# A change to a kernel

A Trainium2 kernel in raw Bass. Each change is traced through the code before it is run; then its result is given, and at the end why.

## The inputs

From the reference program:

~~~python
D_MODEL = 1024
BATCH = 1
SEQ = 512
DEPTH = 2
GRID_W = 64
CTX_LEN = 256
HEAD_DIM = 64
GQA_Q_HEADS = 8
GQA_KV_HEADS = 2
GQA_GROUP = GQA_Q_HEADS // GQA_KV_HEADS
DIFF_HEADS = 4
DIFF_V_DIM = 2 * HEAD_DIM
CONV_CH = 512
CONV_WIDTH = 31
D_FF = -(-8 * D_MODEL // (3 * 256)) * 256
Q_BLOCK = 128
ROPE_THETA = 10000.0
EPS = 1e-6
ATTN_SCALE = HEAD_DIM ** -0.5
GQA_Q_W = GQA_Q_HEADS * HEAD_DIM
GQA_KV_W = GQA_KV_HEADS * HEAD_DIM
DIFF_QK_W = DIFF_HEADS * 2 * HEAD_DIM
DIFF_V_W = DIFF_HEADS * DIFF_V_DIM
CONV_IN_W = 2 * CONV_CH
IN_WIDTHS = (GQA_Q_W, GQA_KV_W, GQA_KV_W, DIFF_QK_W, DIFF_QK_W, DIFF_V_W, CONV_IN_W)
D_IN = sum(IN_WIDTHS)
IN_OFFSETS = tuple(int(v) for v in np.cumsum(IN_WIDTHS)[:-1])
N_BRANCH = 3
kernel_name = "hybrid_gqa_diffattn_conformer_prefix_dit"
~~~

The reference program's inputs, by name, type and shape:

~~~text
x: float32 [1, 512, 1024]
c: float32 [1, 1024]
ctx: float32 [1, 256, 1024]
c_ctx: float32 [1024]
w_mod: float32 [2, 1024, 6144]
b_mod: float32 [2, 6144]
g_norm1: float32 [2, 1024]
w_in: float32 [2, 1024, 3328]
w_gate: float32 [2, 1024, 3072]
b_gate: float32 [2, 3072]
g_q_gqa: float32 [2, 64]
g_k_gqa: float32 [2, 64]
g_q_diff: float32 [2, 64]
g_k_diff: float32 [2, 64]
lambda_q1: float32 [2, 64]
lambda_k1: float32 [2, 64]
lambda_q2: float32 [2, 64]
lambda_k2: float32 [2, 64]
g_subln: float32 [2, 128]
w_dw: float32 [2, 31, 512]
b_dw: float32 [2, 512]
g_conv_ln: float32 [2, 512]
b_conv_ln: float32 [2, 512]
w_a: float32 [2, 512, 1024]
w_b: float32 [2, 512, 1024]
w_c: float32 [2, 512, 1024]
w_out: float32 [2, 1024, 1024]
g_norm2: float32 [2, 1024]
w_ffn_in: float32 [2, 1024, 5632]
w_ffn_out: float32 [2, 2816, 1024]
~~~

## The kernel

This version passes the check below. Parts that the changes do not touch are left out, as marked.

~~~python
from contextlib import ExitStack, contextmanager
import math
import numpy as np
import concourse.bass as bass
from concourse import mybir
F32 = mybir.dt.float32
F32R = mybir.dt.float32r
ALU = mybir.AluOpType
ACT = mybir.ActivationFunctionType
AX_X = mybir.AxisListType.X
P = 128
D = 1024
KC = D // P
DEPTH = 2
LAT, CTX = 512, 256
TOK = LAT + CTX
HEAD = 64
# ... lines 18 to 20 left out
CONV_CH, TAPS = 512, 31
CC = CONV_CH // P
# ... lines 23 to 36 left out
SLOTS, STAGES = 3, 2
MOD_GROUP = 256
MOD_GROUPS = 6 * D // MOD_GROUP
MOD_FIRST = 2 * D // MOD_GROUP
SH1, SC1, GT1, SH2, SC2, GT2 = range(6)
V_C = 0
V_BMOD = V_C + KC * 2
V_G = V_BMOD + DEPTH * 6 * KC * 2
V_BGATE = V_G + DEPTH * 2 * KC * 2
# ... lines 46 to 50 left out
V_LAM = V_BLN + DEPTH * CC
VECS = V_LAM + DEPTH * 4 * HEAD
K_COS, K_SIN, K_ONES, K_BLOCK, K_ID = 0, LAT, 2 * LAT, 2 * LAT + P, 2 * LAT + 2 * P
CONSTS = 2 * LAT + 3 * P
class Counts:
    def __init__(self, banks):
        self.n, self.loops, self.banks = {}, [], banks
    def at(self, name, off=0):
        v = self.n.get(name, 0) + off
        for i, per in self.loops:
            if per.get(name):
                v = i * per[name] + v
        return v
# ... lines 64 to 67 left out
    def repeat(self, eng, n, per):
        for i in range(n):
            before = dict(self.n)
            yield i
            for name in set(self.n) | set(per):
                moved = self.n.get(name, 0) - before.get(name, 0)
# ... lines 74 to 80 stand in the diff
            w += [KC * P, KC * P, KC * P, CC * P] * KC if l == 0 else [KC * P, CC * P] * KC
        w += [KC * P] * KC
        for g, (_, n) in enumerate(GROUPS):
            w += [KC * P] * ((4 if l == 0 and g < 2 else 2) * n)
            w += [n * P] * KC
    return w
# ... lines 87 to 90 left out
def build(nc, xT, vecs, consts, wdw, w_mod, w_in, w_gate, w_br, w_out, w_fi, w_fo, out):
    x_next = nc.dram_tensor("x_next", (P, KC, LAT), F32).ap()
    with ExitStack() as ctx:
        def sb(name, shape, dt):
            return ctx.enter_context(nc.sbuf_tensor(name, shape, dt))
        sems = {}
        def S(name):
# ... lines 98 to 103 stand in the diff
        WLO = sb("WLO", [P, SLOTS, KC * P], F32R)
        STG = sb("STG", [P, STAGES, KC * P], F32)
        X = sb("X", [P, KC, TOK], F32)
        M = sb("M", [P, KC * TOK], F32)
        U = sb("U", [P, CC * UW], F32)
        G = sb("G", [P, TOK], F32)
        T = sb("T", [P, TOK], F32)
        R = sb("R", [P, TOK], F32)
        V = sb("V", [P, V_LAM], F32)
        K = sb("K", [P, CONSTS], F32)
        WDW = sb("WDW", [P, DEPTH, CC, 4 * TAPS4], F32)
        MOD = sb("MOD", [P, DEPTH, 6, KC, 2], F32)
        A = sb("A", [P, DEPTH, 2, KC, 2], F32)
        SCX = sb("SCX", [P, 4 * KC + P - 4], F32R)
# ... lines 118 to 124 left out
        v4 = lambda t, o, a, b: t[:, o:o + a * b].rearrange("p (a b) -> p a b", b=b)
        cat = lambda t, k, n=TOK: v4(t, k * n, 1, n)[:, 0, :]
        QB = RB[:, 0:4 * TOK].rearrange("p (b s t) -> p b s t", b=2, s=2)
        KB = RB[:, 4 * TOK:8 * TOK].rearrange("p (b s t) -> p b s t", b=2, s=2)
        VB = RB[:, 8 * TOK:12 * TOK].rearrange("p (b s k d) -> p b s k d", b=2, s=2, k=6)
        PT = RB[:, 12 * TOK:16 * TOK].rearrange("p (s k q) -> p s k q", s=2, k=6)
        BR = RB[:, :].rearrange("p (s k t) -> p s k t", s=2, k=KC)
        MOD1 = MOD[:, :, :, :, :].rearrange("p l a k s -> p (l a k s)")
        MM = M[:, 0:KC * TOK].rearrange("p (k t) -> p k t", k=KC)
        PR = M[:, 0:4 * TOK].rearrange("p (n t) -> p n t", n=4)
        XG = M[:, 4 * TOK:6 * TOK].rearrange("p (n t) -> p n t", n=2)
# ... lines 136 to 144 stand in the diff
        ps = lambda n, w: ctx.enter_context(nc.psum_tensor(n, [P, w], F32))
        acc = [ps("acc0", 512), ps("acc1", 512)]
        aux = [ps("aux0", 512), ps("aux1", 512)]
        sco = [ps("sco0", 1024), ps("sco1", 1024)]
        def n_tok(l):
            return TOK if l == 0 else LAT
# ... lines 151 to 164 left out
        def attention_items(l):
            return [(j, i, q, k0) for j in range(HEADS) for i, (q, k0, _) in enumerate(qtiles(l))]
# ... lines 167 to 190 left out
        def per_merge(l, b):
            return with_mod(dict(tile=2, acc=2 * nr(l)), mod_here(l, b=b))
        def per_out(l):
            return dict(tile=2, acc=2 * nr(l))
        def per_ffn(l, g):
            return with_mod(dict(tile=2, acc=2 * nr(l), midh=nr(l), mid_chunks=1, mid_half=nr(l) - 1),
# ... lines 197 to 201 left out
        def conv_width(l):
            return UW - TAPS if l == 0 else LAT
# ... lines 204 to 208 left out
        XW = UW - TAPS
        X1 = X[:, :, :].rearrange("p k t -> p (k t)")
# ... lines 211 to 215 left out
        at = {}
# ... lines 217 to 220 left out
        def _(sp):
            c = Counts(banks)
            def tile(src, n):
                t = c.at("tile")
                s = t % STAGES
                if t >= STAGES:
# ... lines 227 to 243 stand in the diff
                for b in range(3):
                    for j in c.repeat(sp, KC, per_merge(l, b)):
                        if mod_here(l, b=b):
                            tile(w_mod[j + (MOD_FIRST + b * KC), 0], KC * P)
                        tile(w_gate[l, j + b * KC], KC * P)
                        if mod_here(l, b=b):
                            tile(w_mod[j + (MOD_FIRST + b * KC), 1], KC * P)
                        tile(w_br[l, j + b * KC], CC * P)
                    if b == 2:
                        sp.wait_ge(S("c_split"), CC * (l + 1))
                        if l == 0:
                            sp.dma_start(X[:, :, :], xT).then_inc(S("x"), 16)
                        else:
                            sp.dma_start(X[:, :, 0:LAT], x_next).then_inc(S("x"), 16)
                for j in c.repeat(sp, 4, per_out(l)):
                    for s in range(2):
                        tile(w_out[l, j * 2 + s], KC * P)
                for g, (k0, n) in enumerate(GROUPS):
                    for f in c.repeat(sp, n, per_ffn(l, g)):
                        for s in range(2):
                            if mod_here(l, g=g):
                                tile(w_mod[f + (MOD_GROUPS + (g + 1) * KC), s], KC * P)
                            tile(w_fi[l, f * 2 + (2 * k0 + s)], KC * P)
                    for j in c.repeat(sp, 4, per_out(l)):
                        for s in range(2):
                            tile(w_fo[l, j * 2 + s][:, k0 * P:(k0 + n) * P], n * P)
                sp.wait_ge(S("x_done"), l + 1)
                if l == 0:
                    sp.dma_start(x_next, X[:, :, 0:LAT]).then_inc(S("saved"), 16)
                    sp.wait_ge(S("saved"), 16)
                    sp.sem_inc(S("x_saved"), 1)
                else:
                    sp.dma_start(out, X[:, :, 0:LAT]).then_inc(S("stored"), 16)
                    sp.wait_ge(S("stored"), 16)
        @block.gpsimd
        def _(pool):
            c = Counts(banks)
            def split(n):
                t = c.at("tile")
                s, g = t % SLOTS, t % STAGES
                for h, (a, w) in enumerate(halves(n)):
                    pool.wait_ge(S("w_hi"), 2 * t + h + 1)
                    nc.gpsimd.tensor_tensor(WLO[:, s, a:a + w], STG[:, g, a:a + w], WHI[:, s, a:a + w].bitcast(F32),
                                            ALU.subtract).then_inc(S("w_split"), 1)
                c.step("tile")
            nc.gpsimd.memset(EC[:, 0:1], EPS).then_inc(S("ec"), 1)
            nc.gpsimd.memset(EC[:, 1:2], HEAD * EPS).then_inc(S("ec"), 1)
            nc.gpsimd.memset(EC[:, 2:3], 0.0).then_inc(S("ec"), 1)
            nc.gpsimd.memset(WDW[:, :, :, TAPS:4 * TAPS4], 0.0).then_inc(S("wdw_zero"), 1)
            nc.gpsimd.memset(SCX[:, :].bitcast(F32), 0.0).then_inc(S("scx_zero"), 1)
# ... lines 294 to 302 stand in the diff
                for b in range(3):
                    for _ in c.repeat(pool, KC, per_merge(l, b)):
                        for m in ([KC, KC, KC, CC] if mod_here(l, b=b) else [KC, CC]):
                            split(m * P)
                for _ in c.repeat(pool, 4, per_out(l)):
                    for s in range(2):
                        split(KC * P)
                for g, (k0, n) in enumerate(GROUPS):
                    for _ in c.repeat(pool, n, per_ffn(l, g)):
                        if mod_here(l, g=g):
                            split(KC * P)
                            split(KC * P)
                        for s in range(2):
                            split(KC * P)
                    for _ in c.repeat(pool, 4, per_out(l)):
                        for s in range(2):
                            split(n * P)
        @block.tensor
        def _(pe):
# ... lines 322 to 331 left out
            def close_acc(mm, b):
                mm.then_inc(S("acc_full"), 1)
# ... lines 334 to 341 left out
            def close_aux(mm):
                mm.then_inc(S("aux_full"), 1)
# ... lines 344 to 356 left out
            def tile(kn, moving, rngs, ready=None, between=None, name=None):
                s = c.at("tile") % SLOTS
                for n, (a, w) in enumerate(rngs):
                    dst = open_acc()
                    for k in range(kn):
                        if n == 0 and k in (0, kn // 2):
                            wait_half(k // (kn // 2))
                        if ready and n == 0:
                            pe.wait_ge(S(ready[0]), ready[1] + k + 1)
                        if between and n == len(rngs) - 1 and k == kn // 2:
                            between()
                        mm = product(dst[:, 0:w], WHI[:, s, k * P:(k + 1) * P], WLO[:, s, k * P:(k + 1) * P],
                                     moving[:, 0, k, a:a + w], moving[:, 1, k, a:a + w], k == 0, k == kn - 1)
                    at[name, n] = c.at("acc")
                    close_acc(mm, acc.index(dst))
                tile_end.append(("acc_full", c.at("acc") + 1))
                c.step("tile")
            def tile_chunks(name, rngs):
                s = c.at("tile") % SLOTS
                for n, (a, w) in enumerate(rngs):
                    dst = open_acc(0)
                    for k in range(KC):
                        if n == 0 and k in (0, KC // 2):
                            wait_half(k // (KC // 2))
                        mm = product(dst[:, 0:w], WHI[:, s, k * P:(k + 1) * P], WLO[:, s, k * P:(k + 1) * P],
# ... lines 382 to 389 left out
            def mod_half(q):
                if q == 0:
                    pe.wait_ge(S("mod_row"), c.at("mod") + 1)
                s = c.at("tile") % SLOTS
                for k in range(4):
                    if k % 2 == 0:
                        wait_half(k // 2)
                    for w in (WHI, WLO):
                        mm = nc.tensor.matmul(sco[0][:, 0:MOD_GROUP], SCX[:, 4 * (4 * q + k):4 * (4 * q + k) + P],
                                              w[:, s, k * MOD_GROUP:(k + 1) * MOD_GROUP],
                                              start=(q == k == 0 and w is WHI), stop=(q == 1 and k == 3 and w is WLO))
                mm.then_inc(S("mod_full"), 1)
                mod_halves.step("mod")
                tile_end.append(("mod_full", mod_halves.at("mod") + 1))
                c.step("tile")
                c.step("mod", q)
            def turn_mod():
                pe.wait_ge(S("mod_row"), c.at("mod") + 1)
                pe.wait_ge(S("mod_sum"), c.at("mod"))
                pe.sem_inc(S("pe_turn"), 1)
                for k in range(2):
                    t = nc.tensor.transpose(sco[1][:, 4 * k:4 * k + 4], MROW[:, k * P:(k + 1) * P], IDENT[0:4, 0:4])
                t.then_inc(S("mod_turned"), 1)
# ... lines 413 to 425 left out
            def scores(l, g, j, q, k0):
# ... lines 427 to 430 left out
                for a, w, o in ([(0, LAT, 0), (LAT, CTX, LAT)] if k0 == 0 else [(LAT, CTX, 0)]):
                    for n, (x, y) in enumerate(((0, 0), (0, 1), (1, 0))):
                        for m in range(2):
                            h = slice(m * HEAD, m * HEAD + HEAD)
                            mm = nc.tensor.matmul(sco[m][:, o:o + w], QB[h, j % 2, x, q:q + P], KB[h, kv, y, a:a + w],
                                                  start=n == 0, stop=n == 2)
                            if n == 2 and (k0 or a):
                                mm.then_inc(S(f"scored{m}"), 1)
                c.step("sc")
            def turn_probs(name, slot, k0):
                c.step("pn")
                pe.wait_ge(S("pn"), c.at("pn"))
                ks = list(range(k0, 6))
# ... lines 444 to 449 left out
            def weigh(name, j, k0, turned):
# ... lines 451 to 453 left out
                for k in range(k0, 6):
                    mm = product(dst[:, 0:256], VB[:, kv, 0, k, :], VB[:, kv, 1, k, :],
# ... lines 456 to 462 left out
            def attention(l):
# ... lines 464 to 469 left out
                def slot(j, s):
# ... lines 471 to 475 left out
                    uses = lambda t: [at[(l, j + 1, t), r] for r in range(len(dict(next_tiles(l, j + 1))[t]))]
                    if s == ends["q"] + 1:
                        head_sums(0, n, (l, j + 1, "qs"), uses("q"))
                    if j + 1 >= 4 and s == ends["k"] + 1:
                        head_sums(1, TOK, (l, j + 1, "ks"), uses("k"))
# ... lines 481 to 503 left out
                at["attention", l] = dict(c.n)
            def norm_sums(n, src):
                for a, w in halves(n):
                    dst = open_acc()
                    close_acc(nc.tensor.matmul(dst[:, 0:w], ONES, src[:, a:a + w], start=True, stop=True), acc.index(dst))
            def norm(l, k, n):
# ... lines 510 to 523 stand in the diff
                tile(KC, H, wide, ready=("h_ready", 2 * KC * l), name=(l, 0, "k"))
                tile(KC, H, slim, name=(l, 0, "q"), between=lambda: head_sums(1, TOK, (l, 0, "ks"), uses("k", wide)))
                tile(KC, H, wide, name=(l, 0, "v"), between=lambda: head_sums(0, n, (l, 0, "qs"), uses("q", slim)))
                tile(KC, H, slim, name=(l, 0, "a"), between=lambda: turn_v((l, 0, "vt"), uses("v", wide)))
                attention(l)
                for b in range(3):
                    for j in range(1):
                        for _ in c.repeat(pe, KC, per_merge(l, b)):
                            if mod_here(l, b=b):
                                mod_half(0)
                            tile(KC, H, slim)
                            if mod_here(l, b=b):
                                mod_half(1)
                            tile(CC, BR[:, :, 4 * (b % 2):4 * (b % 2) + 4, :], slim,
                                 ready=(("bsplit", 8 * l + 4 * b) if b < 2 else ("c_split", CC * l)),
                                 between=turn_mod if mod_here(l, b=b) else None)
# ... lines 540 to 547 left out
                for _ in c.repeat(pe, 4, per_out(l)):
                    for s in range(2):
                        tile(KC, H, slim, ready=("msplit", KC * l))
                norm(l, 1, n)
                for g, (k0, m) in enumerate(GROUPS):
                    for _ in c.repeat(pe, m, per_ffn(l, g)):
                        for s in range(2):
                            if mod_here(l, g=g):
                                mod_half(s)
                            tile(KC, H, slim, ready=(("h_ready", 2 * KC * l + KC) if s == 0 and g == 0 else None),
                                 between=turn_mod if s == 1 and mod_here(l, g=g) else None)
# ... lines 559 to 562 left out
        def _(act):
            c = Counts(banks)
            split = Counts(banks)
# ... lines 566 to 577 left out
            def hi():
                t = split.at("tile")
                if t == len(tile_width):
                    return
                s, g, n = t % SLOTS, t % STAGES, tile_width[t]
                act.wait_ge(S(f"w_load{g}"), t // STAGES * 16 + 16)
                if t >= SLOTS:
                    name, value = tile_end[t - SLOTS]
                    act.wait_ge(S(name), value)
                for a, w in halves(n):
                    nc.scalar.activation(WHI[:, s, a:a + w], STG[:, g, a:a + w], ACT.Copy).then_inc(S("w_hi"), 1)
                split.step("tile")
            def fn(dst, src, f, sem=None, **kw):
                ins = nc.scalar.activation(dst, src, f, **kw)
                if sem:
                    ins.then_inc(S(sem), 1)
                return ins
            def exp_set():
                nc.scalar.preload_act_table_set("natural_log_exp_and_others")
# ... lines 597 to 602 left out
            def evac_norm(l, p, use, a, w, g):
                b = take(use)
                gain = V_GQK + 4 * l + g
                fn(XG[:, p, a:a + w], acc[b][:, 0:w], ACT.Identity, scale=V[:, gain:gain + 1], bias=EC[:, 2:3], sem="xgw")
                fn(XS[:, p, a:a + w], acc[b][:, 0:w], ACT.Square, sem=f"acc_free{b}")
            def norm_factor(name, n, is_q):
# ... lines 609 to 617 left out
                fn(R[:, 0:n], R[:, 0:n], ACT.Exp, scale=-0.5, sem="rs")
            def normed_hi(dst, p, n):
                c.step("y")
                act.wait_ge(S("y"), c.at("y"))
                fn(dst[:, 0, 0:n], XG[:, p, 0:n], ACT.Copy, sem="qhi")
            def evac_copy(dst, use, w, sem=None):
                b = take(use)
                fn(dst, acc[b][:, 0:w], ACT.Copy, sem=f"acc_free{b}")
            def values_hi(name, kv):
                for i in range(2):
                    b = take_aux(at[name, i])
                    fn(VB[:, kv, 0, 3 * i:3 * i + 3, :], v4(aux[b], 0, 3, P), ACT.Copy, sem="vhi")
# ... lines 630 to 636 left out
            def exp(m, g, k0):
# ... lines 638 to 640 left out
                fn(PR[:, slot, 0:n], sco[m][:, 0:n], ACT.Exp, bias=NM[:, slot:slot + 1], accum_out=L[:, slot:slot + 1], sem="exp" if m else "exp0")
                c.step(f"sc{m}")
            def turned_hi(name, col, k0):
                for i in range(2 if k0 == 0 else 1):
# ... lines 645 to 647 left out
                    fn(PT[:, 0, kk, col:col + P], v4(aux[b], 0, m, P), ACT.Copy, sem="pth")
            def weighted(g, k0):
# ... lines 650 to 653 left out
                fn(PR[:, slot, 0:n], PR[:, slot, 0:n], ACT.Copy, scale=RLN[:, g % 2:g % 2 + 1], sem="pb")
            def sub_factor(l, g):
# ... lines 656 to 658 left out
                fn(o, aux[b][:, 0:256], ACT.Ln, scale=1.0 / P, bias=EC[:, 0:1], sem=f"aux_free{b}")
                act.wait_ge(S(f"aux_free{b}"), banks["aux"][u][1] + 2)
                fn(o, o, ACT.Exp, scale=-0.5, sem="orr")
            def attention(l):
                items = attention_items(l)
                n = n_tok(l)
                def slot(j, s):
# ... lines 666 to 674 left out
                    for t, r, done in ends[s]:
# ... lines 676 to 689 left out
                        else:
                            evac_copy(XS[:, 1, a:a + w], u, w)
                            if done:
                                act.wait_ge(S(f"acc_free{banks['acc'][u][0]}"), banks["acc"][u][1] + 2)
                                fn(XS[:, 1, 0:n], XS[:, 1, 0:n], ACT.Sigmoid, sem="sig")
# ... lines 695 to 705 left out
                for g, (j, i, q, k0) in enumerate(items):
# ... lines 707 to 716 left out
                    if j < 4:
                        b = take(at[l, g, "o"])
                        for m in range(2):
                            rows = slice(m * HEAD, m * HEAD + HEAD)
                            fn(X[rows, j, q:q + P], acc[b][rows, m * P:(m + 1) * P], ACT.Copy,
                               sem=f"acc_free{b}" if m else "oraw")
                    elif i % 2:
                        b = take(at[l, g, "o"])
                        fn(X[:, j, q - P:q + P], acc[b][:, 0:256], ACT.Copy, sem="oraw")
                        fn(OSQ, acc[b][:, 0:256], ACT.Square, sem=f"acc_free{b}")
# ... lines 727 to 730 left out
                c.n.update((k, at["attention", l][k]) for k in ("acc", "aux"))
            def mod_row():
                act.wait_ge(S("mod_turned"), c.at("mod") + 1)
                act.wait_ge(S("mod_full"), c.at("modt", 2) + 1)
                fn(MROW, sco[0][0:4, 0:MOD_GROUP], ACT.Copy, sem="mod_row")
                c.step("mod")
# ... lines 737 to 753 stand in the diff
                        sh = MOD[:, l, SH1 if k == 0 else SH2, j, s:s + 1]
                        fn(MM[:, j, a:a + w], MM[:, j, a:a + w], ACT.Identity, scale=A[:, l, k, j, s:s + 1], bias=sh, sem="naf")
                        c.step("naf")
                    act.wait_ge(S("naf"), c.at("naf"))
                    fn(H[:, 0, j, 0:n], MM[:, j, 0:n], ACT.Copy, sem="nhi")
            act.sem_inc(S("acc_free0"), 1)
# ... lines 760 to 764 left out
            act.sem_inc(S("mod_row"), 1)
            act.sem_inc(S("acc_full"), 1)
            act.sem_inc(S("mod_full"), 1)
            act.sem_inc(S("mod_turned"), 1)
            fn(SC[:, :, :], v4(V, V_C, KC, 2), ACT.Silu, sem="silu_c")
            act.wait_ge(S("silu_c"), 1)
            act.wait_ge(S("scx_zero"), 1)
            fn(SCX4[:, :, 0:2], SC[:, :, :], ACT.Copy, sem="scx_hi")
            exp_set()
            c.step("lam", 2)
# ... lines 775 to 787 stand in the diff
                if l:
                    act.wait_ge(S("x_done"), l)
                norm(l, 0, TOK)
                hi()
                act.wait_ge(S("glu"), glu_count(l, 0))
                for r, (a, w) in enumerate(wide):
                    evac_norm(l, 1, at[(l, 0, "k"), r], a, w, 1)
                hi()
                for r, (a, w) in enumerate(slim):
                    evac_norm(l, 0, at[(l, 0, "q"), r], a, w, 0)
                norm_factor((l, 0, "ks"), TOK, False)
                normed_hi(KB[:, 0, :, :], 1, TOK)
                hi()
# ... lines 801 to 805 left out
                hi()
# ... lines 807 to 809 left out
                hi()
# ... lines 811 to 814 left out
                for k in range(KC):
                    fn(BR[:, 0, k, 0:n], X[:, k, 0:n], ACT.Copy, sem="bhi")
                for b in range(3):
                    if b == 0:
                        act.wait_ge(S("bsplit"), 8 * (l + 1))
                        for ch in range(CC):
                            fn(XC(l, ch), U[:, 0:conv_width(l)], ACT.Identity, scale=EC[:, 2:3],
                               bias=V[:, V_BDW + CC * l + ch:V_BDW + CC * l + ch + 1], sem="cbias")
                    for j in c.repeat(act, KC, per_merge_act(l, b)):
# ... lines 824 to 829 left out
                        for i, (a, w) in enumerate(slim):
# ... lines 831 to 834 left out
                            fn(G[:, a:a + w], acc[b_][:, 0:w], ACT.Sigmoid,
                               bias=V[:, bass.ds(j + (V_BGATE + 24 * l + 8 * b), 1)], sem=f"acc_free{b_}")
# ... lines 837 to 844 left out
                    if b == 1:
# ... lines 846 to 848 left out
                        for ch in range(CC):
                            c.step("lcen")
                            act.wait_ge(S("lcen"), c.at("lcen"))
                            fn(US(l, ch), XC(l, ch), ACT.Square, sem="lsq")
                        for a, w in conv_halves(l):
                            b_ = wait_acc()
                            fn(U[:, UW + a:UW + a + w], acc[b_][:, 0:w], ACT.Ln, scale=1.0 / CONV_CH, bias=EC[:, 0:1], sem=f"acc_free{b_}")
                            act.wait_ge(S(f"acc_free{b_}"), c.pair("acc", -1)[1] + 2)
                        fn(U[:, UW:UW + w0], U[:, UW:UW + w0], ACT.Exp, scale=-0.5, sem="lrs")
                        for ch in range(CC):
# ... lines 859 to 861 left out
                            fn(XC(l, ch), XC(l, ch), ACT.Silu, scale=V[:, V_GLN + o:V_GLN + o + 1], bias=V[:, V_BLN + o:V_BLN + o + 1], sem="lsw")
                            c.step("lsw")
                            act.wait_ge(S("lsw"), c.at("lsw"))
                            for s, o, m in conv_pieces(0, n):
                                fn(BR[:, 0, ch, s:s + m], X1[:, ch * XW + o:ch * XW + o + m], ACT.Copy, sem="chi")
                c.step("mdone", 1)
                act.wait_ge(S("mdone"), c.at("mdone"))
                for k in range(KC):
                    fn(H[:, 0, k, 0:n], MM[:, k, 0:n], ACT.Copy, sem="mhi")
# ... lines 871 to 877 left out
                for g, (k0, m) in enumerate(GROUPS):
                    for f in c.repeat(act, m, dict(per_ffn(l, g), modt=2 * mod_here(l, g=g))):
# ... lines 880 to 883 left out
                        for i, (a, w) in enumerate(slim):
# ... lines 885 to 887 left out
                            fn(G[:, a:a + w], acc[b_][:, 0:w], ACT.Silu, sem=f"acc_free{b_}")
# ... lines 889 to 895 left out
                        for i, (a, w) in enumerate(slim):
# ... lines 897 to 899 left out
                            fn(BR[:, 0, f, a:a + w], T[:, a:a + w], ACT.Copy, sem="midh")
# ... lines 901 to 906 left out
        def _(dve):
# ... lines 908 to 917 left out
            def tt(dst, a, b, op):
                return nc.vector.tensor_tensor(dst, a, b, op)
            def rope(p, uses):
# ... lines 921 to 926 left out
                tt(G[:, 0:LAT], G[:, 0:LAT], SIN, ALU.mult).then_inc(S("rope"), 1)
                tt(XG[:, p, 0:LAT], XG[:, p, 0:LAT], COS, ALU.mult).then_inc(S("rope"), 1)
                c.step("rope", 2)
                dve.wait_ge(S("rope"), c.at("rope"))
                tt(XG[:, p, 0:LAT], XG[:, p, 0:LAT], G[:, 0:LAT], ALU.add).then_inc(S("rope2"), 1)
                c.step("rope2")
            def normed(p, n):
# ... lines 934 to 936 left out
                tt(XG[:, p, 0:n], XG[:, p, 0:n], R[:, 0:n], ALU.mult).then_inc(S("y"), 1)
                c.step("y")
            def normed_lo(dst, p, n):
                c.step("qhi")
                dve.wait_ge(S("qhi"), c.at("qhi"))
                tt(dst[:, 1, 0:n], XG[:, p, 0:n], dst[:, 0, 0:n].bitcast(F32), ALU.subtract).then_inc(S("qk"), 1)
            def values_lo(name, kv):
                for i in range(2):
                    b, _ = banks["aux"][at[name, i]]
# ... lines 946 to 949 left out
            def maximum(m, g, k0):
# ... lines 951 to 953 left out
                nc.vector.tensor_reduce(NM[:, slot:slot + 1], sco[m][:, 0:n], AX_X, ALU.max, negate=True).then_inc(S(f"max{m}"), 1)
                c.step(f"sc{m}")
            def turned_lo(name, col, k0):
                for i in range(2 if k0 == 0 else 1):
                    b, _ = banks["aux"][at[name, i]]
# ... lines 959 to 964 left out
            def gqa_probs(g, k0):
                n = TOK if k0 == 0 else CTX
                for m in range(2):
# ... lines 968 to 970 left out
                    nc.vector.tensor_scalar(PR[:, s, 0:n], PR[:, s, 0:n], RL[:, s:s + 1], None, ALU.mult).then_inc(S("pn"), 1)
            def diff_factors(l, g):
# ... lines 973 to 975 left out
                tt(RLN[:, g % 2:g % 2 + 1], RL[:, s + 1:s + 2], NEGLAM[:, l:l + 1], ALU.mult).then_inc(S("rl"), 1)
            def diff_probs(g, k0):
# ... lines 978 to 981 left out
                nc.vector.scalar_tensor_tensor(PR[:, s, 0:n], PR[:, s, 0:n], RL[:, s:s + 1], PR[:, s + 1, 0:n],
                                               ALU.mult, ALU.add).then_inc(S("pn"), 1)
            def sub_norm(l, g, j, q):
# ... lines 985 to 987 left out
                nc.vector.scalar_tensor_tensor(o, o, GS[:, l:l + 1], ORS[:, g // 2 % 2, :], ALU.mult, ALU.mult).then_inc(S("od"), 1)
            def gate_conv(l, ch):
                c.step("sig")
                dve.wait_ge(S("sig"), c.at("sig"))
                for s, o, m in conv_pieces(0, n_tok(l)):
                    u = U[:, ch * UW + PAD + o:ch * UW + PAD + o + m]
                    tt(u, u, XS[:, 1, s:s + m], ALU.mult).then_inc(S("glu"), 1)
# ... lines 995 to 1041 left out
                c.n.update((k, at["attention", l][k]) for k in ("acc", "aux"))
            def mod_group(g):
                c.step("mod")
                dve.wait_ge(S("mod_turned"), c.at("mod") + 1)
                dst = MOD1[:, bass.ds(g * 4, 4)].rearrange("p (k s) -> p k s", s=2)
                src = v4(sco[1], 0, 2, 4)
                bias = V[:, bass.ds(g * 4 + V_BMOD, 4)].rearrange("p (k s) -> p k s", s=2)
# ... lines 1049 to 1059 stand in the diff
                        dve.wait_ge(S("nsq"), c.at("nsq", j + 1))
                        own("nadd", tt(MM[:, 0, 0:n], MM[:, 0, 0:n], MM[:, j, 0:n], ALU.add))
                    c.step("nsq", KC)
                c.step("nrs")
                dve.wait_ge(S("nrs"), c.at("nrs"))
                def lo(j):
# ... lines 1066 to 1071 stand in the diff
                        lo(j - 2)
                lo(KC - 2)
                lo(KC - 1)
            def residual(l, j, rngs, part, final=None):
                for a, w in rngs:
                    b = wait_acc()
                    ps_ = stream_pieces(a, w)
                    for k, (s, m, st) in enumerate(ps_):
                        nc.vector.scalar_tensor_tensor(
                            X[:, j, s:s + m], acc[b][:, s - a:s - a + m], MOD[:, l, part, j, st:st + 1],
                            X[:, j, s:s + m], ALU.mult, ALU.add).then_inc(S(f"acc_free{b}" if k == len(ps_) - 1 else "xpart"), 1)
            def all_evacuated():
                for back in (1, 2):
                    b, n = c.pair("acc", -back)
                    dve.wait_ge(S(f"acc_free{b}"), n + 2)
            for name in ("madd", "mod_sum", "mid_chunks", "mid_half"):
# ... lines 1088 to 1105 stand in the diff
                tt(LM[:, 12 + l:13 + l], LM[:, 9 + 2 * l:10 + 2 * l], LM[:, 8 + 2 * l:9 + 2 * l], ALU.subtract).then_inc(S("lam_sub"), 1)
                dve.wait_ge(S("lam_sub"), l + 1)
                nc.vector.tensor_scalar(NEGLAM[:, l:l + 1], LM[:, 12 + l:13 + l], -init, None, ALU.add).then_inc(S("lam_neg"), 1)
# ... lines 1109 to 1119 stand in the diff
                norm(l, 0, TOK)
                rope(1, [at[(l, 0, "k"), r] for r in range(len(wide))])
                normed(1, TOK)
                normed_lo(KB[:, 0, :, :], 1, TOK)
                rope(0, [at[(l, 0, "q"), r] for r in range(len(slim))])
                normed(0, n)
# ... lines 1126 to 1128 left out
                for k in range(KC):
                    c.step("bhi")
                    dve.wait_ge(S("bhi"), c.at("bhi"))
                    tt(BR[:, 1, k, 0:n], X[:, k, 0:n], BR[:, 0, k, 0:n].bitcast(F32), ALU.subtract).then_inc(S("bsplit"), 1)
                def merge(b, j):
                    c.step("acc", nr(l))
                    for a, w in slim:
                        wait_read(dve, c, "acc", nr(l))
                        b_ = wait_acc()
                        if b == 0:
                            tt(MM[:, j, a:a + w], G[:, a:a + w], acc[b_][:, 0:w], ALU.mult).then_inc(S(f"acc_free{b_}"), 1)
                        else:
                            dve.wait_ge(S("madd"), c.at("madd") + 1)
                            tt(T[:, a:a + w], G[:, a:a + w], acc[b_][:, 0:w], ALU.mult).then_inc(S(f"acc_free{b_}"), 1)
                            dve.wait_ge(S(f"acc_free{b_}"), c.pair("acc", -1)[1] + 2)
                            tt(MM[:, j, a:a + w], MM[:, j, a:a + w], T[:, a:a + w], ALU.add).then_inc(S("madd"), 1)
# ... lines 1145 to 1148 left out
                for b in range(2):
                    pr = dict(per_merge(l, b), madd=nr(l) if b else 0, tap=TAPS4)
                    for c2 in c.repeat(dve, 2, {k: 4 * v for k, v in pr.items()}):
                        for q in c.repeat(dve, 4, pr):
# ... lines 1153 to 1161 left out
                tt(sum_, XC(l, 0), XC(l, 1), ALU.add).then_inc(S("lad"), 1)
                c.step("lad")
                for ch in (2, 3):
                    dve.wait_ge(S("lad"), c.at("lad"))
                    tt(sum_, sum_, XC(l, ch), ALU.add).then_inc(S("lad" if ch == 2 else "lsum"), 1)
# ... lines 1167 to 1186 left out
                for ch in range(CC):
                    tt(XC(l, ch), XC(l, ch), U[:, UW:UW + w0], ALU.mult).then_inc(S("lnx"), 1)
# ... lines 1189 to 1204 left out
                for k in range(KC):
                    c.step("mhi")
                    dve.wait_ge(S("mhi"), c.at("mhi"))
                    tt(H[:, 1, k, 0:n], MM[:, k, 0:n], H[:, 0, k, 0:n].bitcast(F32), ALU.subtract).then_inc(S("msplit"), 1)
# ... lines 1209 to 1215 left out
                for g, (k0, m) in enumerate(GROUPS):
                    for f in c.repeat(dve, m, per_ffn(l, g)):
# ... lines 1218 to 1220 left out
                        for i, (a, w) in enumerate(slim):
# ... lines 1222 to 1225 left out
                            tt(T[:, a:a + w], G[:, a:a + w], acc[b_][:, 0:w], ALU.mult).then_inc(S(f"acc_free{b_}"), 1)
# ... lines 1227 to 1236 left out
def kernel(**inputs):
# ... lines 1238 to 1257 left out
    w_mod = np.ascontiguousarray(a["w_mod"].reshape(DEPTH, 2, 4, P, MOD_GROUPS, MOD_GROUP).transpose(0, 4, 1, 3, 2, 5)
# ... lines 1259 to 1264 left out
    lam = np.stack([a[k] for k in ("lambda_q1", "lambda_k1", "lambda_q2", "lambda_k2")], axis=1)
# ... lines 1266 to 1277 left out
    wdw = np.ascontiguousarray(a["w_dw"].reshape(DEPTH, TAPS, CC, P).transpose(3, 0, 2, 1))
# ... lines 1279 to 1285 left out
    consts = np.concatenate([np.cos(ang), np.sin(ang) * sign, np.ones((P, P)), same, np.eye(P)], axis=1).astype(f32)
# ... lines 1287 to 1296 left out
~~~

## The check

Each version is built for the chip and then run in the instruction-level simulator with its race detector on. The run must end, and the outputs must be finite and agree with the reference within bounds. A version can fail by a data race, a semaphore race, a deadlock, NaN or inf, wrong values, a read of memory that it has not written, or a refusal by the build. The simulator fills memory that was never written with NaN and refuses most reads of bytes that still belong to an earlier tile. The race detector takes semaphore waits and drains, with what follows from them, as order. Queue order serves between TensorE's matmuls and transposes, except in the row-tile case below; on another engine it does not order a compute instruction's write after an earlier compute instruction's read, whatever the distance. It also counts as data races, when nothing orders them, two engines on one PSUM bank and 32-partition quadrant, reads included; two matmuls from different row tiles of one tiling mode into one bank and quadrant; and two Pool instructions in which different Q7 cores both read or both write the same 16 partitions, the cores being counted from each operand's start partition. A wait on an engine's compute instruction covers its earlier compute instructions. Most reads of SBUF or PSUM bytes last written under another tensor's name are refused, padding included.

## Change 1, to the kernel above

~~~diff
--- before.py
+++ after.py
@@ -74,7 +74,7 @@
                 assert moved in (0, per.get(name, 0)), (name, moved, per.get(name, 0))
                 self.n[name] = before.get(name, 0) + per.get(name, 0)
 def weight_tiles():
-    w = [KC * P] * (2 * MOD_FIRST)
+    w = []
     for l in range(DEPTH):
         w += [KC * P] * 26
         for b in range(3):
@@ -98,6 +98,8 @@
             if name not in sems:
                 sems[name] = ctx.enter_context(nc.semaphore("s_" + name))
             return sems[name]
+        with nc.sbuf_tensor("FIRST", [P, 2 * MOD_FIRST, KC * P], F32) as FIRST:
+            pass
         H = sb("H", [P, 2, KC, TOK], F32R)
         RB = sb("RB", [P, 2 * KC * TOK], F32R)
         WHI = sb("WHI", [P, SLOTS, KC * P], F32R)
@@ -136,9 +138,11 @@
         XS = M[:, 6 * TOK:8 * TOK].rearrange("p (n t) -> p n t", n=2)
         OSQ, ORS = T[:, 512:768], T[:, 0:512].rearrange("p (n q) -> p n q", n=2)
         MROW = R[0:4, 64:64 + MOD_GROUP]
+        FROW = [G[0:2, 16 + 256 * i:16 + 256 * (i + 1)] for i in range(2)]
+        first = [g for i in range(MOD_FIRST // 2) for g in (i, i + MOD_FIRST // 2)]
         LAMS = U[:, 0:VECS - V_LAM]
         SCX4 = SCX[:, 0:4 * KC].rearrange("p (k s) -> p k s", s=4)
-        SC = v4(R, 0, KC, 2)
+        SC = v4(G, 0, KC, 2)
         LM = R[:, 16:32]
         COS, SIN = K[:, K_COS:K_COS + LAT], K[:, K_SIN:K_SIN + LAT]
         ONES, BLOCK, IDENT = (K[:, o:o + P] for o in (K_ONES, K_BLOCK, K_ID))
@@ -227,17 +231,21 @@
                     sp.wait_ge(S("w_split"), 2 * (t - STAGES + 1))
                 sp.dma_start(STG[:, s, 0:n], src).then_inc(S(f"w_load{s}"), 16)
                 c.step("tile")
+            def first_groups(i):
+                for n in (2 * i, 2 * i + 1):
+                    sp.dma_start(FIRST[:, 2 * n:2 * n + 2, :], w_mod[first[n]].rearrange("q p d -> p q d")).then_inc(S(f"f_load{n}"), 16)
             sp.dma_start(V[:, :], vecs[:, 0:V_LAM]).then_inc(S("vecs"), 16)
             sp.dma_start(LAMS, vecs[:, V_LAM:VECS]).then_inc(S("lams"), 16)
-            sp.dma_start(K[:, :], consts).then_inc(S("consts"), 16)
-            sp.dma_start(WDW[:, :, :, 0:TAPS], wdw).then_inc(S("wdw"), 16)
+            sp.dma_start(K[:, K_ONES:CONSTS], consts[:, K_ONES:CONSTS]).then_inc(S("consts"), 16)
             sp.dma_start(X[:, :, :], xT).then_inc(S("x"), 16)
-            for i in c.repeat(sp, MOD_FIRST, dict(tile=2)):
-                for q in range(2):
-                    tile(w_mod[i, q], KC * P)
+            for i in range(MOD_FIRST // 2):
+                first_groups(i)
             for l in range(DEPTH):
                 for t in [0, 2, 1, 3, *range(4, 10)]:
                     tile(w_in[l, t], KC * P)
+                    if l == 0 and t == 2:
+                        sp.dma_start(K[:, 0:K_ONES], consts[:, 0:K_ONES]).then_inc(S("angles"), 16)
+                        sp.dma_start(WDW[:, :, :, 0:TAPS], wdw).then_inc(S("wdw"), 16)
                 for h in range(4):
                     for t in (1, 0, 2, 3):
                         tile(w_in[l, 10 + 4 * h + t], KC * P)
@@ -294,9 +302,6 @@
             nc.gpsimd.memset(T[:, :], 0.0).then_inc(S("t_zero"), 1)
             pool.wait_ge(S("lam_mul"), 4)
             nc.gpsimd.memset(U[:, :], 0.0).then_inc(S("u_zero"), 1)
-            for _ in c.repeat(pool, MOD_FIRST, dict(tile=2)):
-                split(KC * P)
-                split(KC * P)
             for l in range(DEPTH):
                 for _ in range(26):
                     split(KC * P)
@@ -510,14 +515,36 @@
                 c.step("nadd", KC if (l, k) == (0, 0) else KC - 1)
                 pe.wait_ge(S("nadd"), c.at("nadd"))
                 norm_sums(n, T if (l, k) == (0, 0) else MM[:, 0, :])
-            pe.wait_ge(S("consts"), 16)
+            def first_rows(n):
+                pe.wait_ge(S(f"f_load{n}"), 16)
+                if n >= 2:
+                    pe.wait_ge(S("f_row"), n - 1)
+                for k in range(KC):
+                    mm = nc.tensor.matmul(sco[0][0:2, 512 * (n % 2):512 * (n % 2) + MOD_GROUP], SC[:, k, :],
+                                          FIRST[:, 2 * n + k // 4, k % 4 * MOD_GROUP:(k % 4 + 1) * MOD_GROUP],
+                                          start=k == 0, stop=k == KC - 1)
+                mm.then_inc(S("f_full"), 1)
+            def first_turn(n):
+                pe.wait_ge(S("f_row"), n + 1)
+                if n >= 2:
+                    pe.wait_ge(S("f_sum"), n - 1)
+                for k in range(2):
+                    t = nc.tensor.transpose(sco[1][:, 512 * (n % 2) + 2 * k:512 * (n % 2) + 2 * k + 2],
+                                            FROW[n % 2][:, k * P:(k + 1) * P], IDENT[0:2, 0:2])
+                t.then_inc(S("f_turned"), 1)
+            pe.wait_ge(S("silu_c"), 1)
+            for n in range(0, MOD_FIRST, 2):
+                first_rows(n)
+                first_rows(n + 1)
+                if n == 0:
+                    pe.wait_ge(S("consts"), 16)
+                    norm(0, 0, TOK)
+                first_turn(n)
+                first_turn(n + 1)
             pe.wait_ge(S("scx"), 1)
-            for _ in c.repeat(pe, MOD_FIRST, dict(tile=2, mod=1)):
-                mod_half(0)
-                mod_half(1)
-                turn_mod()
             for l in range(DEPTH):
-                norm(l, 0, TOK)
+                if l:
+                    norm(l, 0, TOK)
                 wide, slim = ranges(l, True), ranges(l, False)
                 n = n_tok(l)
                 uses = lambda t, rngs: [at[(l, 0, t), r] for r in range(len(rngs))]
@@ -737,17 +764,28 @@
                 c.step("modt", 2)
             def per_merge_act(l, b):
                 return dict(per_merge(l, b), modt=2 * mod_here(l, b=b))
-            def norm(l, k, n):
-                exp_set()
-                if (l, k) != (0, 0):
-                    for j in range(KC):
-                        fn(MM[:, j, 0:n], X[:, j, 0:n], ACT.Square, sem="nsq")
+            def norm_root(n):
                 for i, (a, w) in enumerate(halves(n)):
                     b = wait_acc()
                     fn(R[:, a:a + w], acc[b][:, 0:w], ACT.Ln, scale=1.0 / D, bias=EC[:, 0:1], sem=f"acc_free{b}")
                     act.wait_ge(S(f"acc_free{b}"), c.pair("acc", -1)[1] + 2)
                 fn(R[:, 0:n], R[:, 0:n], ACT.Exp, scale=-0.5, sem="nrs")
+            def norm(l, k, n):
+                if (l, k) != (0, 0):
+                    exp_set()
+                    for j in range(KC):
+                        fn(MM[:, j, 0:n], X[:, j, 0:n], ACT.Square, sem="nsq")
+                    norm_root(n)
                 for j in range(KC):
+                    if (l, k) == (0, 0):
+                        if j % 2 == 0:
+                            first_row(j)
+                            first_row(j + 1)
+                            if j == 0:
+                                norm_root(n)
+                            act.wait_ge(S("f_gain"), j // 2 + 1)
+                        if j >= KC - 2:
+                            hi()
                     c.step("ntm")
                     act.wait_ge(S("ntm"), c.at("ntm"))
                     for a, w, s in stream_pieces(0, n):
@@ -775,13 +813,13 @@
             act.wait_ge(S("lam"), 4)
             fn(LM[:, 8:12], LM[:, 0:4], ACT.Exp, sem="lam_exp")
             act.wait_ge(S("x"), 16)
-            for _ in range(SLOTS - 1):
-                hi()
-            for i in c.repeat(act, MOD_FIRST, dict(tile=2, mod=1, modt=2)):
-                hi()
-                fn(MM[:, i, :], X[:, i, :], ACT.Square, sem="nsq")
-                hi()
-                mod_row()
+            for j in range(KC):
+                fn(MM[:, j, :], X[:, j, :], ACT.Square, sem="nsq")
+            def first_row(n):
+                act.wait_ge(S("f_full"), n + 1)
+                if n >= 2:
+                    act.wait_ge(S("f_turned"), n - 1)
+                fn(FROW[n % 2], sco[0][0:2, 512 * (n % 2):512 * (n % 2) + MOD_GROUP], ACT.Copy, sem="f_row")
             for l in range(DEPTH):
                 wide, slim = ranges(l, True), ranges(l, False)
                 n = n_tok(l)
@@ -1049,11 +1087,22 @@
                 tt(dst, src[:, :, 0:2], bias, ALU.add).then_inc(S("mod_part"), 1)
                 dve.wait_ge(S("mod_part"), c.at("mod"))
                 tt(dst, src[:, :, 2:4], dst, ALU.add).then_inc(S("mod_sum"), 1)
+            def first_sum(n):
+                g = first[n]
+                dve.wait_ge(S("f_turned"), n + 1)
+                tt(MOD1[:, g * 4:g * 4 + 4], sco[1][:, 512 * (n % 2):512 * (n % 2) + 4], V[:, V_BMOD + g * 4:V_BMOD + g * 4 + 4],
+                   ALU.add).then_inc(S("f_sum"), 1)
+            def first_gain(i):
+                ks = slice(2 * i, 2 * i + 2)
+                dve.wait_ge(S("f_sum"), 2 * i + 2)
+                nc.vector.scalar_tensor_tensor(A[:, 0, 0, ks, :], MOD[:, 0, SC1, ks, :], 1.0, v4(V, V_G, KC, 2)[:, ks, :],
+                                               ALU.add, ALU.mult).then_inc(S("f_gain"), 1)
             def norm(l, k, n):
-                dve.wait_ge(S("mod_sum"), c.at("mod") + 1)
-                nc.vector.scalar_tensor_tensor(
-                    A[:, l, k, :, :], MOD[:, l, SC1 if k == 0 else SC2, :, :], 1.0,
-                    v4(V, V_G + (2 * l + k) * KC * 2, KC, 2), ALU.add, ALU.mult).then_inc(S("mod_gain"), 1)
+                if (l, k) != (0, 0):
+                    dve.wait_ge(S("mod_sum"), c.at("mod") + 1)
+                    nc.vector.scalar_tensor_tensor(
+                        A[:, l, k, :, :], MOD[:, l, SC1 if k == 0 else SC2, :, :], 1.0,
+                        v4(V, V_G + (2 * l + k) * KC * 2, KC, 2), ALU.add, ALU.mult).then_inc(S("mod_gain"), 1)
                 c.step("acc", 2)
                 if (l, k) != (0, 0):
                     for j in range(1, KC):
@@ -1066,6 +1115,24 @@
                     c.step("nhi")
                     dve.wait_ge(S("nhi"), c.at("nhi"))
                     tt(H[:, 1, j, 0:n], MM[:, j, 0:n], H[:, 0, j, 0:n].bitcast(F32), ALU.subtract).then_inc(S("h_ready"), 1)
+                if (l, k) == (0, 0):
+                    for j in range(KC):
+                        if j == 4:
+                            first_sum(2)
+                            first_sum(3)
+                            first_gain(1)
+                        tt(MM[:, j, 0:n], X[:, j, 0:n], R[:, 0:n], ALU.mult).then_inc(S("ntm"), 1)
+                    for i in range(KC // 2):
+                        if i >= 2:
+                            first_sum(2 * i)
+                            first_sum(2 * i + 1)
+                            first_gain(i)
+                        if i:
+                            lo(2 * i - 2)
+                            lo(2 * i - 1)
+                    lo(KC - 2)
+                    lo(KC - 1)
+                    return
                 for j in range(KC):
                     tt(MM[:, j, 0:n], X[:, j, 0:n], R[:, 0:n], ALU.mult).then_inc(S("ntm"), 1)
                     if j >= 2:
@@ -1088,18 +1155,16 @@
                 dve.sem_inc(S(name), 1)
             dve.wait_ge(S("vecs"), 16)
             dve.wait_ge(S("consts"), 16)
-            dve.wait_ge(S("wdw"), 16)
-            dve.wait_ge(S("wdw_zero"), 1)
             dve.wait_ge(S("lams"), 16)
             dve.wait_ge(S("scx_hi"), 1)
             tt(SCX4[:, :, 2:4], SC[:, :, :], SCX4[:, :, 0:2].bitcast(F32), ALU.subtract).then_inc(S("scx"), 1)
             for l in range(DEPTH):
                 for m in range(2):
                     o = (l * 4 + m * 2) * HEAD
-                    tt(G[:, (2 * l + m) * HEAD:(2 * l + m + 1) * HEAD], LAMS[:, o:o + HEAD], LAMS[:, o + HEAD:o + 2 * HEAD], ALU.mult).then_inc(S("lam_mul"), 1)
+                    tt(G[:, 512 + (2 * l + m) * HEAD:512 + (2 * l + m + 1) * HEAD], LAMS[:, o:o + HEAD], LAMS[:, o + HEAD:o + 2 * HEAD], ALU.mult).then_inc(S("lam_mul"), 1)
             dve.wait_ge(S("lam_mul"), 4)
             for i in range(4):
-                nc.vector.tensor_reduce(LM[:, i:i + 1], G[:, i * HEAD:(i + 1) * HEAD], AX_X, ALU.add).then_inc(S("lam"), 1)
+                nc.vector.tensor_reduce(LM[:, i:i + 1], G[:, 512 + i * HEAD:512 + (i + 1) * HEAD], AX_X, ALU.add).then_inc(S("lam"), 1)
             dve.wait_ge(S("lam_exp"), 1)
             for l in range(DEPTH):
                 init = 0.8 - 0.6 * math.exp(-0.3 * l)
@@ -1109,11 +1174,16 @@
                 nc.vector.tensor_scalar(GS[:, l:l + 1], V[:, V_GSUB + l:V_GSUB + l + 1], 1.0 - init, None, ALU.mult).then_inc(S("lam_neg"), 1)
             dve.wait_ge(S("lam_neg"), 4)
             dve.wait_ge(S("t_zero"), 1)
-            for i in c.repeat(dve, MOD_FIRST, dict(mod=1, nsq=1, nadd=1)):
+            for i in range(KC):
                 c.step("nsq")
                 dve.wait_ge(S("nsq"), c.at("nsq"))
                 own("nadd", tt(T[:, :], T[:, :], MM[:, i, :], ALU.add))
-                mod_group(i)
+            first_sum(0)
+            first_sum(1)
+            first_gain(0)
+            dve.wait_ge(S("angles"), 16)
+            dve.wait_ge(S("wdw"), 16)
+            dve.wait_ge(S("wdw_zero"), 1)
             for l in range(DEPTH):
                 wide, slim = ranges(l, True), ranges(l, False)
                 n = n_tok(l)
~~~

### Trace

**Step 1. Hunks in order.**
- `weight_tiles` drops 16 entries (MOD_FIRST = 2·1024/256 = 8).
- `FIRST` [128, 16, 1024] F32 is opened and closed before `H`.
- New `FROW` and `first`. `SC` moves from R to G[0:16].
- SP: `consts` is split (`consts`, `angles`), `wdw` comes later, and eight `f_load{n}` loads replace 16 tiles.
- Pool: 16 splits are gone.
- PE: `first_rows`, `first_turn`, and norm(0,0) moved between them.
- ACT: `norm_root`, `first_row` inside norm(0,0), squares up front, two `hi()` at j = 6, 7.
- DVE: `first_sum`, `first_gain`, a separate order for norm(0,0), lambda products at G[512:768], waits moved.

**Step 2. Where does FIRST lie?** It takes 64 KiB per partition. `H` is 2·8·768·4 = 49152 bytes and `RB` the same. If the freed space is reused from its start, FIRST covers H and the first 16384 bytes of RB, which are QB (12288) and 4096 of KB. WHI, STG, X, M and G lie beyond. Group n occupies bytes 8192n to 8192n+8191. The peak does not grow, since H and RB exceed it.

**Step 3. Does ACT write H over groups PE has yet to read?** `H[:, 0, j]` starts at 3072j. At j=0, ACT has waited `f_full` 1 and 2, freeing 0..16383; j=0,1 end at 6144. At j=2,3 `f_full` is 4, and the end is 12288. At j=4,5 it is 6 (49152 free), end 18432. At j=6,7 it is 8, end 24576. Each write lies in bytes already released by `mm.then_inc(S("f_full"), 1)`, and the loads of those groups were waited by PE through `f_load{n}`.

**Step 4. The low half by DVE?** `H[:, 1, j]` starts at 24576+3072j. lo(0), lo(1) reach 30720, inside group 3; DVE has by then run `first_sum(3)`, which waits `f_turned` 4, behind PE's rows of group 3. lo(2), lo(3) reach 36864 (groups 3, 4), after `first_sum(5)`. lo(4) to lo(7) run after `first_sum(7)`. QB and KB are written after the k and q projections, later still. H is wholly rewritten at n=768 before its reads as H, so no byte is read under FIRST's name.

**Step 5. Can the handshakes lock?**
- PE: rows 0, rows 1, consts, norm sums (needs `nadd` 8), turn 0 (needs `f_row` 1), turn 1.
- ACT: squares, row 0, row 1, `norm_root`. The squares let DVE reach `nadd` 8. DVE then waits `f_turned` 1, which PE gives after the sums, and makes `f_gain` 1. Bank credits for the sums come from ACT's early increments.
- Then DVE waits `angles`. SP issues that after w_in tiles 0 and 2, its tiles number 0 and 1, both below STAGES, so SP has waited for nothing.
- Middle: DVE gives ntm 1..4, then `first_sum(2)` needs `f_turned` 3. ACT finishes j=0,1, then rows 2, 3 (`f_turned` 1, 2). PE rows 2 needs `f_row` 1, turn 2 needs `f_row` 3 and `f_sum` 1. DVE makes `f_gain` 2 and ntm 5..8.
- ACT j=4: row 4 needs `f_full` 5 and `f_turned` 3, both available. DVE i=1 does lo(0), lo(1) on nhi 1, 2, then i=2 makes `f_gain` 3. Last: lo(2), lo(3) need nhi 4, reached after ACT j=3; i=3 makes `f_gain` 4 for j=6.
No cycle appears.

**Step 6. PSUM.** `sco[0]` and `sco[1]` are two banks each, and n%2 picks one. Rows n waits `f_row` n-1, the ACT read of n-2. Turn n waits `f_sum` n-1, the DVE read of n-2. Each row group starts with k==0 in its own bank; the page "PSUM — Partial Sum Buffer" in the Trainium skill says a start clears only bits of that bank, and the groups never interleave there. The second transpose clears bits, not data. The first attention score into sco[1] follows `h_ready` of the last chunks, behind DVE's `first_sum(7)`.

**Step 7. G.** FROW[1] is G[0:2, 272:528], while the lambda products occupy 512:768: sixteen columns overlap. Is the copy ordered after the reduction's read? ACT runs `act.wait_ge(S("lam"), 4)` before any `first_row`, and that count comes from the four reductions. The overlap is ordered. FROW reuse waits `f_turned` n-1. SC in 0:16 is untouched until rope, which waits on PE projections made after every row matmul.

**Step 8. R and LM.** `norm_root` overwrites LM[16:32]. DVE's lambda steps end with `lam_neg` 4 before `nadd`, PE waits `nadd`, and ACT waits those sums. ACT's own exponent is covered through `lam_exp` in the same chain.

**Step 9. Values.** `first` = 0,4,1,5,2,6,3,7. Groups 0..3 are SH1 chunks, 4..7 SC1 chunks. For i, MOD1[4g:4g+4] is k = 2i, 2i+1 with both streams, matching `ks`. FIRST[:, 2n + k//4, k%4·256...] follows the [q, P, 4·256] layout. The transposes put columns 2k+s, matching `(k s)` and the bias slice. Plain fp32 matmul needs no hi/lo sum. Operands are legal: fp32 on both sides, output rows 0:2, input rows 0:2 against IDENT[0:2, 0:2], one PSUM input for the DVE add.

**Step 10. Counts.** Tiles fall by 16 on SP, Pool, PE, ACT and in `tile_width`. ACT's lead is again two tiles, from the hi() at j = 6, 7. `mod` now starts at 0 everywhere. The first merge group waits `mod_row` 1 and `mod_sum` 1, met by the credits; ACT waits `mod_full` 3 and PE `mod_row` 2, real ones. `mod_part` has no credit and waits 1 after one increment. Attention's readers of sco are not held by the old mod counts. Callers of `mod_group` are left out; its group is an argument.

**Step 11. Moved reads and removed waits.** PE reads ONES and IDENT after `consts` 16, COS and SIN are read by rope after `angles`, and WDW waits precede layer 0. norm(0,0) no longer raises `mod_gain`; the printed ACT norm never waited for it. The exp table is set before `lam_exp`, and only Copy, Square, Exp, Ln and Identity follow up to the end of norm(0,0). ACT's initial wait for `vecs` is in lines left out. `own` is left out too; the unlooped use in other norms shows it needs no repeat.

**Step 12. Weighing.** No fault follows from the printed lines. The riskiest access is the low-half H write over group 3, closed by `dve.wait_ge(S("f_turned"), n + 1)` in `first_sum(3)` before lo(0). The remaining doubt is the use of a closed tensor handle and hidden helpers. The forecast is a pass.

Verdict before the run: it passes the check (chance of passing: 84 in 100).

### Result

The version passed the check. It also gave the right result on a Trainium2 chip.

## Why change 1 passed

A near version failed with a data race:

~~~text
RaceCondition: Single-core race (core 0)
WRITE(R) without proper synchronization with prior op READ(R) which is PE instruction #23, but this WRITE is only synchronized with PE instructions through #17.
Prior Instruction I-2400 :  PE Matmult wait:S[s_f_row]>=1 out=[dt.float32@sco0_set:[[1024, 2], [1, 256]]] in=[dt.float32@FIRST_set+4096:[[16384, 128], [1, 256]], dt.float32@R_set:[[768, 128], [1, 2]]] start_tensor_calc=True stop_tensor_calc=False tile_size=(128, 32) tile_position=(0, 0) 
[cut]
~~~

From that version to this one:

~~~diff
--- before.py
+++ after.py
@@ -139,9 +139,9 @@
         OSQ, ORS = T[:, 512:768], T[:, 0:512].rearrange("p (n q) -> p n q", n=2)
         MROW = R[0:4, 64:64 + MOD_GROUP]
-        FROW = [G[0:2, 256 * (i + 1):256 * (i + 2)] for i in range(2)]
+        FROW = [G[0:2, 16 + 256 * i:16 + 256 * (i + 1)] for i in range(2)]
         first = [g for i in range(MOD_FIRST // 2) for g in (i, i + MOD_FIRST // 2)]
         LAMS = U[:, 0:VECS - V_LAM]
         SCX4 = SCX[:, 0:4 * KC].rearrange("p (k s) -> p k s", s=4)
-        SC = v4(R, 0, KC, 2)
+        SC = v4(G, 0, KC, 2)
         LM = R[:, 16:32]
         COS, SIN = K[:, K_COS:K_COS + LAT], K[:, K_SIN:K_SIN + LAT]
@@ -1162,8 +1162,8 @@
                 for m in range(2):
                     o = (l * 4 + m * 2) * HEAD
-                    tt(G[:, (2 * l + m) * HEAD:(2 * l + m + 1) * HEAD], LAMS[:, o:o + HEAD], LAMS[:, o + HEAD:o + 2 * HEAD], ALU.mult).then_inc(S("lam_mul"), 1)
+                    tt(G[:, 512 + (2 * l + m) * HEAD:512 + (2 * l + m + 1) * HEAD], LAMS[:, o:o + HEAD], LAMS[:, o + HEAD:o + 2 * HEAD], ALU.mult).then_inc(S("lam_mul"), 1)
             dve.wait_ge(S("lam_mul"), 4)
             for i in range(4):
-                nc.vector.tensor_reduce(LM[:, i:i + 1], G[:, i * HEAD:(i + 1) * HEAD], AX_X, ALU.add).then_inc(S("lam"), 1)
+                nc.vector.tensor_reduce(LM[:, i:i + 1], G[:, 512 + i * HEAD:512 + (i + 1) * HEAD], AX_X, ALU.add).then_inc(S("lam"), 1)
             dve.wait_ge(S("lam_exp"), 1)
             for l in range(DEPTH):
~~~

The copy of silu(c) that PE multiplies must stay intact through all eight groups, yet `norm_root` runs after only the first two. It writes `R[:, a:a + w]`, then `R[:, 0:n]`. PE issues 16 row matmuls, two norm sums and four transposes before group 2, so its first matmul is number 23, counted from 1. The near version kept `SC` in R. Its message names that read: `FIRST_set+4096` is slot 4, group 2, with `R_set` as the other operand and `s_f_row>=1`. The write is synchronized only through #17, the first norm sum. The message cuts off the writer; it is likely the first `ACT.Ln` into R.

Here `SC = v4(G, 0, KC, 2)` takes the operand out of R. G[0:16] then needs its own protection: `FROW` covers 16:272 and 272:528, and the lambda products move to 512:768, since at 0:256 they would overwrite SC. Rope, the next printed user of G, waits for projections that PE issues after every row matmul. The sixteen columns 512:528 shared by the lambda products and `FROW[1]` are ordered by `act.wait_ge(S("lam"), 4)`.

The rule, that a write needs a semaphore path from the other engine's reads, comes from the check and the message. The chip result is given only for this version; none is given for the near one.

The trace in hindsight. The forecast was right. Step 7 decided it: SC at G 0:16 is clear of FROW and of the lambda products, and rope comes later. Step 8 examined R only for LM and did not mention that `norm_root` would overwrite an SC left there, so the reason for the move stays unnamed. The last step ranks the H write over group 3 first; that is also closed, by `first_sum(3)` before `lo(0)`. Steps 10 and 11 rest partly on left-out lines: what guards the attention reads, the callers of `mod_group`, `own`, and ACT's wait for `vecs`. The pass settles in the simulator the doubts about those helpers and about using the closed `FIRST` handle.

To carry over. When a preamble step is interleaved with a later phase, list every operand the still-pending matmuls read, small stationary ones included, and check that no buffer written by the phase moved between them holds one, unless each write is ordered by a semaphore path after the reads of the bytes it covers. After relocating such an operand, check the new buffer's earlier scratch users too.
